# A change to a kernel

A Trainium2 kernel in raw Bass. Each change is traced through the code before it is run; then its result is given, and at the end why.

## The inputs

From the reference program:

~~~python
D_MODEL = 2048
BATCH = 1
SEQ = 512
DEPTH = 1
CHUNK = 64
Q_BLOCK = 128
D_MIX = D_MODEL
FOX_WIDTH = D_MIX // 2
GLA_WIDTH = D_MIX - FOX_WIDTH
FOX_HEAD_DIM = 128
FOX_HEADS = FOX_WIDTH // FOX_HEAD_DIM
GLA_HEADS = 4
GLA_DV = GLA_WIDTH // GLA_HEADS
GLA_DK = GLA_DV // 2
GLA_KEY_WIDTH = GLA_HEADS * GLA_DK
GLA_GATE_RANK = 16
GLA_GATE_TEMP = 16.0
D_FF = 4 * D_MODEL
N_MOD = 6
EPS = 1e-6
IN_SIZES = (FOX_WIDTH, FOX_WIDTH, FOX_WIDTH, FOX_HEADS,
            GLA_KEY_WIDTH, GLA_KEY_WIDTH, GLA_WIDTH, GLA_GATE_RANK, GLA_WIDTH)
IN_OFFSETS = tuple(int(o) for o in np.cumsum(IN_SIZES)[:-1])
D_IN_PROJ = int(sum(IN_SIZES))
kernel_name = "hymba_fox_gla_sandwich_adaln_block"
_drawn_inputs = setup_inputs
def setup_inputs(seed: int = 0) -> dict:
    key = jax.random.key(seed)
    ks = jax.random.split(key, 20)
    nrm = lambda k, shape, s: jax.random.normal(k, shape, jnp.float32) * s
    gain = lambda k, shape: 1.0 + nrm(k, shape, 0.02)
    L = DEPTH
    return {
        "x": nrm(ks[0], (BATCH, SEQ, D_MODEL), 1.0),
        "c": nrm(ks[1], (BATCH, D_MODEL), 1.0),
        "w_ada": nrm(ks[2], (L, D_MODEL, N_MOD * D_MODEL), 0.5 * D_MODEL ** -0.5),
        "b_ada": nrm(ks[3], (L, N_MOD * D_MODEL), 0.02),
        "g_pre_mix": gain(ks[4], (L, D_MODEL)),
        "g_post_mix": gain(ks[5], (L, D_MODEL)),
        "w_in": nrm(ks[6], (L, D_MODEL, D_IN_PROJ), D_MODEL ** -0.5),
        "b_fgate": 2.0 + nrm(ks[7], (L, FOX_HEADS), 0.1),
        "w_gla_a2": nrm(ks[8], (L, GLA_GATE_RANK, GLA_KEY_WIDTH), GLA_GATE_RANK ** -0.5),
        "b_gla_a2": nrm(ks[9], (L, GLA_KEY_WIDTH), 0.02),
        "g_fox_out": gain(ks[10], (L, FOX_HEADS, FOX_HEAD_DIM)),
        "g_gla_out": gain(ks[11], (L, GLA_HEADS, GLA_DV)),
        "w_out": nrm(ks[12], (L, D_MIX, D_MODEL), D_MIX ** -0.5),
        "g_pre_mlp": gain(ks[13], (L, D_MODEL)),
        "g_post_mlp": gain(ks[14], (L, D_MODEL)),
        "w_mlp_in": nrm(ks[15], (L, D_MODEL, D_FF), D_MODEL ** -0.5),
        "w_mlp_out": nrm(ks[16], (L, D_FF, D_MODEL), D_FF ** -0.5),
    }
def setup_inputs(seed=0):
    import zlib
    import numpy as np
    out = dict(_drawn_inputs(seed))
    spreads = {}
    factors = {'g_pre_mix': 6.624,
     'g_post_mix': 21.421,
     'b_fgate': 6.149,
     'b_gla_a2': 8.0,
     'g_fox_out': 200.0,
     'g_gla_out': 70.855,
     'g_pre_mlp': 84.828,
     'g_post_mlp': 106.097}
    for name, (base, spread) in spreads.items():
        noise = np.random.default_rng([zlib.crc32(name.encode()), seed]).standard_normal(out[name].shape)
        drawn = base * np.exp(spread * noise) if base else spread * noise
        out[name] = __import__('jax').numpy.asarray(drawn.astype(out[name].dtype))
    for name, factor in factors.items():
        out[name] = (out[name] * factor).astype(out[name].dtype)
    return out
~~~

## The kernel

This version passes the check below. Parts that the changes do not touch are left out, as marked.

~~~python
from contextlib import ExitStack
import numpy as np
import concourse.bass as bass
from concourse import mybir
F32 = mybir.dt.float32
F32R = mybir.dt.float32r
ALU = mybir.AluOpType
ACT = mybir.ActivationFunctionType
AX_X = mybir.AxisListType.X
P = 128
KIB = 1024
def build_block(nc, x, c, w_ada, b_ada, g_pre_mix, g_post_mix, w_in, b_fgate, w_gla_a2, b_gla_a2,
                g_fox_out, g_gla_out, w_out, g_pre_mlp, g_post_mlp, w_mlp_in, w_mlp_out, out):
    _, SEQ, D = x.shape
    KT = D // P
    TB = SEQ // P
    FOX_HEADS, FOX_DIM = g_fox_out.shape[1:]
    GLA_HEADS, GLA_DV = g_gla_out.shape[1:]
    RANK, GLA_KEYS = w_gla_a2.shape[1:]
    GLA_DK = GLA_KEYS // GLA_HEADS
    FOX_WIDTH = FOX_HEADS * FOX_DIM
    GLA_WIDTH = GLA_HEADS * GLA_DV
    D_FF = w_mlp_in.shape[2]
    CHUNK = 64
# ... lines 25 to 29 left out
    FF_COL = 3 * FOX_WIDTH
    GQ_COL = FF_COL + FOX_HEADS
    GK_COL = GQ_COL + GLA_KEYS
    GV_COL = GK_COL + GLA_KEYS
    GA_COL = GV_COL + GLA_WIDTH
    GR_COL = GA_COL + RANK
    TILES = 6
    FOX_GROUPS = FOX_HEADS // 2
# ... lines 38 to 41 left out
    MM_O = KT // 4
# ... lines 43 to 53 left out
    Q_GF = 1
# ... lines 55 to 60 left out
    F_COL = M_BLOCKS
    G_COL = F_COL + FOX_GROUPS
# ... lines 63 to 65 left out
    w_in_t = w_in[0].rearrange("(k p) n -> p k n", p=P)
# ... lines 67 to 69 left out
    with ExitStack() as ctx:
        base = 16512
        R_A = base
        R_B = R_A + 64 * KIB
        R_C = R_B + 32 * KIB
        R_G = R_C + 48 * KIB
        R_T = R_G + 12 * KIB
        R_AD = R_G + 32 * KIB
        R_GG = R_AD + 16 * KIB
# ... lines 79 to 109 left out
        wm_raw = at("wm_raw", [P, KT, 40], R_T + 8 * KIB)
        wm_hi = at("wm_hi", [P, KT, 40], R_GG, F32R)
        wm_lo = at("wm_lo", [P, KT, 40], R_G + 17 * KIB, F32R)
# ... lines 113 to 141 left out
        ag_bc_last = at("ag_bc_last", [P, 2, 512], R_B)
        ada0 = [at(f"ada0{u}", [P, KT, P], R_AD + 8 * KIB * u) for u in range(2)]
        gg = at("gg", [P, D], R_GG)
# ... lines 145 to 153 left out
        ones = small("ones", [P, P])
# ... lines 155 to 174 left out
        B_A2, B_GFOX, B_GGLA = 0, GLA_HEADS, GLA_HEADS + FOX_HEADS
        pair = [ctx.enter_context(nc.psum_tensor(f"pair{b}", [P, 2, 512], F32)) for b in range(4)]
        bank = [pair[b // 2][:, b % 2, :] for b in range(8)]
        BA, BB = bank[6], bank[7]
        cum_dram = nc.dram_tensor("cum_scratch", (FOX_HEADS, SEQ), F32, kind="Internal").ap()
        x1_dram = nc.dram_tensor("x1_scratch", (SEQ, D), F32, kind="Internal").ap()
        x1_t = x1_dram.rearrange("(t p) d -> p t d", p=P)
        hid_dram = nc.dram_tensor("hid_scratch", (FBS - 2, P, 14, 2 * HALF), F32, kind="Internal").ap()
        def sem(name):
            return ctx.enter_context(nc.semaphore(name))
        x_in = [sem(f"x_in{t}") for t in range(TB)]
# ... lines 186 to 192 stand in the diff
        bg_in = sem("bg_in")
        a2_in = sem("a2_in")
        cum_out = sem("cum_out")
# ... lines 196 to 217 left out
        wm_zero = sem("wm_zero")
        wm_hid = sem("wm_hid")
        wm_lod = sem("wm_lod")
# ... lines 221 to 227 left out
        am_sum = sem("am_sum")
        am_col = sem("am_col")
        ada_mul = [sem("ada_mul_act"), sem("ada_mul_pool")]
        ada_acc = [sem("ada_acc0"), sem("ada_acc1")]
        ada_sum = sem("ada_sum")
        ada_col = sem("ada_col")
# ... lines 234 to 244 left out
        fox_pv = sem("fox_pv")
        fox_out = sem("fox_out")
# ... lines 247 to 273 left out
        y_mul = sem("y_mul")
# ... lines 275 to 322 left out
        HID_SLOT = (0, 6, 2, 4, 5, 3, 1)
# ... lines 324 to 371 left out
        block = ctx.enter_context(nc.Block())
        @block.sync
        def _(sp):
# ... lines 375 to 377 left out
            def load_fox(r, mm, wait=True):
                if wait:
                    slot_free(r * MM_G + mm)
                dst = group_view(w_raw[mm % 2])
                for k in range(2):
                    src = w_in_t[:, 2 * mm + k, 0:3 * FOX_WIDTH].rearrange("p (s n) -> p s n", s=3)
# ... lines 384 to 387 left out
            def load_gla(h, mm):
                slot_free((FOX_GROUPS + h) * MM_G + mm)
                dst = group_view(w_raw[mm % 2])
                k = slice(2 * mm, 2 * mm + 2)
                for t, col, width in ((GQ, GQ_COL, GLA_DK), (GK, GK_COL, GLA_DK), (GV0, GV_COL, GLA_DV),
                                      (GR0, GR_COL, GLA_DV)):
                    sp.dma_start(dst[:, :, t * P:t * P + width],
                                 w_in_t[:, k, bass.ds(h * width + col, width)]).then_inc(w_in_s[mm % 2], 16)
# ... lines 396 to 409 left out
            def load_m2(u, role):
                dst = v_raw[raw_at[u][role]]
# ... lines 412 to 417 left out
            def load_hidden(o):
                q = hid_at[o]
                for h, block in enumerate(blocks_of(PAIR_OF[o // 7])):
                    src = hid_dram[block].rearrange("p (l s) n -> p l s n", l=2)[:, :, HID_SLOT[o % 7], :]
                    sp.dma_start(hid_part(hid_r[h], q).bitcast(F32), src).then_inc(hop_in[q], 16)
# ... lines 423 to 426 left out
            def load_ada(summed, col_a, col_b):
                for u, col in enumerate((col_a, col_b)):
                    sp.wait_ge(ada_acc[u], summed)
                    sp.dma_start(ada0[u][:, :, :], w_ada_t[:, :, bass.ds(col, P)]).then_inc(ada_in[u], 16)
            def load_f(f, i):
                sp.wait_ge(am_used, f * F_ITEMS + (F_USED + i - 1))
                for part, col in enumerate((SCALE_F, SHIFT_F)):
                    sp.dma_start(af_item[i % 2][:, :, part, :],
                                 w_ada_t[:, 2 * i:2 * i + 2, bass.ds(f * 512 + col, 512)]).then_inc(am_in[i % 2], 16)
            def load_g(h, i):
                sp.wait_ge(am_used, h * G_ITEMS + (G_USED + i - 1))
                for part in range(2):
                    k = 4 * i + 2 * part
                    sp.dma_start(ag_item[i % 2][:, 2 * part:2 * part + 2, :],
                                 w_ada_t[:, k:k + 2, bass.ds(h * 512 + GATE_M, 512)]).then_inc(am_in[i % 2], 16)
# ... lines 442 to 445 left out
            def load_gate(q, k, col, g_post):
                load_ada(q, k * 2 * P + col, k * 2 * P + col + P)
                sp.wait_ge(ada_col, q)
                sp.dma_start(bg_bc[:, 0, :], b_ada[0:1, bass.ds(k * 2 * P + col, 2 * P)].to_broadcast([P, 2 * P]))\
                    .then_inc(bg_in, 16)
                sp.dma_start(bg_bc[:, 1, :], g_post[0:1, bass.ds(k * 2 * P, 2 * P)].to_broadcast([P, 2 * P]))\
                    .then_inc(bg_in, 16)
            def load_am(n):
# ... lines 454 to 456 left out
                k = slice(2 * (n % 8), 2 * (n % 8) + 2)
                for part, col in enumerate((SCALE_M, SHIFT_M)):
                    sp.dma_start(am_item[n % 4][:, :, part, :], w_ada_t[:, k, col + cols:col + cols + 512])\
                        .then_inc(am_in[n % 4], 16)
# ... lines 461 to 466 stand in the diff
            load_am(1)
            load_x(2)
# ... lines 469 to 471 left out
            load_fox(0, 0, wait=False)
            load_am(8)
# ... lines 474 to 484 stand in the diff
            load_fox(0, MM_G - 1)
            def load_cumb(f):
                sp.wait_ge(ev_act, 3 * f + 1)
                for n in range(2):
                    sp.dma_start(cumb[n][:, :], cum_dram[bass.ds(2 * f + n, 1), :].to_broadcast([P, SEQ]))\
# ... lines 490 to 496 stand in the diff
                    if mm == 1:
                        sp.wait_ge(cum_out, 16)
                        load_cumb(r - 1)
                    for i in F_AT.get(mm, ()):
                        load_f(r - 1, i)
            for mm in range(MM_G):
                load_gla(0, mm)
                if mm == 0:
                    load_cumb(FOX_GROUPS - 1)
                for i in F_AT.get(mm, ()):
                    load_f(FOX_GROUPS - 1, i)
            with sp.Fori(0, GLA_HEADS - 1) as h:
                for mm in range(MM_G):
                    load_gla(h + 1, mm)
                    if mm == 0:
                        sp.wait_ge(ev_act, 3 * (FOX_GROUPS + h) + 1)
                        sp.dma_start(a2h[:, :], w_gla_a2[0, :, bass.ds(h * P, P)]).then_inc(a2_in, 16)
                    if mm in G_AT:
                        load_g(h, G_AT[mm])
                    if mm == 3:
                        sp.wait_ge(am_col, h + G_COL)
                        load_g_rows(h, ag_bc)
            sp.wait_ge(gla_z, GLA_HEADS - 1)
            sp.dma_start(a2h[:, :], w_gla_a2[0, :, (GLA_HEADS - 1) * P:GLA_HEADS * P]).then_inc(a2_in, 16)
# ... lines 521 to 534 stand in the diff
                    for t in range(TB):
                        sp.dma_start(x_res[:, t, :], x_t[:, t, :]).then_inc(xres_in[t], 16)
            for b in range(FBS):
                for mm in range(MM_O):
                    load_m1(b, mm)
                    if b % 2 == 0 and mm == 2:
                        load_gate(Q_GF + b // 2, b // 2, GATE_F, g_post_mlp)
                    if b and mm == MM_O - 1 and b - 1 < FBS - 2:
                        store_hidden(b - 1)
            for n, role in enumerate((B11, B22)):
                sp.wait_ge(ada_acc[n], Q_GF + FBS // 2)
# ... lines 546 to 601 left out
        def _(pe):
# ... lines 603 to 606 left out
            def group_steps(r, first, slot, misc_step=None):
                for k in range(KT):
# ... lines 609 to 619 left out
                    for b in range(TILES):
# ... lines 621 to 623 left out
                        last = split_mm(bank[b][:, :], (hi[:, cols], lo[:, cols]),
# ... lines 625 to 633 left out
            def f_columns(f):
                pe.wait_ge(am_used, f * F_ITEMS + (F_USED + F_ITEMS))
                for part in range(2):
                    for j in range(4):
# ... lines 638 to 646 stand in the diff
                pe.wait_ge(ada_acc[1], q + 1)
                pe.matmul(dst[:, 0:2 * P], ones[:, :], acc[:, :], start=True, stop=True).then_inc(ada_sum, 1)
            def fox_value(f, half):
# ... lines 650 to 652 left out
                else:
                    pe.wait_ge(am_col, f + F_COL)
                for t in range(TB):
                    last = pe.transpose((BB, BA)[half][:, t * P:t * P + P], grp[:, VA + half, t * P:t * P + P], ident[:, :])
# ... lines 657 to 666 left out
            def fox_slot(s, f):
# ... lines 668 to 671 left out
                if s % 3 == 2 and 5 <= s <= 26:
# ... lines 673 to 676 left out
                    else:
                        pe.wait_ge(fox_out, 9 * f + j)
# ... lines 679 to 681 left out
                if s % 3 == 1 and 7 <= s <= 28:
# ... lines 683 to 690 left out
                    last.then_inc(fox_pv, 1)
                if s == 31:
                    pe.wait_ge(fox_out, 9 * f + 8)
                    fox_out_transpose(f, 7).then_inc(fox_pv, 1)
# ... lines 695 to 701 stand in the diff
                    pe.wait_ge(a2_in, 16 * (h + 1))
                    pe.wait_ge(fox_out, 9 * FOX_GROUPS)
                    pe.wait_ge(fox_max, 8 * FOX_GROUPS)
                    pe.wait_ge(am_col, h + G_COL)
                    pe.matmul(BA[:, :], a2h[:, :], ga_t[:, :], start=True, stop=True).then_inc(gla_z, 1)
# ... lines 707 to 717 left out
                if s in (10, 13):
# ... lines 719 to 722 left out
                    for n in range(4):
                        t, rows = (n + 4 * (s == 13)) // 2, slice(CHUNK * (n % 2), CHUNK * (n % 2) + CHUNK)
# ... lines 725 to 727 left out
                if s in (16, 17):
                    if s == 16:
                        pe.wait_ge(gla_state, 2 * h + 2)
                    for n in range(4):
                        ch = n + 4 * (s == 17)
                        rows = slice(CHUNK * (n % 2), CHUNK * (n % 2) + CHUNK)
                        last = pe.matmul((BA, BB)[s - 16][rows, (n // 2) * GLA_DV:(n // 2 + 1) * GLA_DV],
# ... lines 735 to 737 left out
                if s in (23, 24):
                    if s == 23:
                        pe.wait_ge(gla_norm, h + 1)
                    half = s - 23
                    for t in range(TB):
# ... lines 743 to 751 stand in the diff
            pe.wait_ge(rows_in, 16 * 9)
            pe.transpose(bank[5][:, 0:6 * KT], rows_a[:, :], ident[0:6 * KT, 0:6 * KT])
            pe.transpose(bank[5][:, 128:148], rows_b[:, :], ident[0:20, 0:20]).then_inc(rows_tr, 1)
            for k in range(KT):
# ... lines 756 to 760 left out
                for t in range(TB):
                    last = pe.transpose(bank[k % TILES][:, t * P:t * P + P], x_raw[:, t, k * P:k * P + P], ident[:, :])
                last.then_inc(x_tr, 1)
            def start_slot(s):
                if s == 0:
                    pe.wait_ge(xt_act, KT)
                if s % 8 == 0:
                    block = s // 8
                    pe.wait_ge(am_used, 8 * (block + 1))
                    if block:
                        pe.wait_ge(am_col, block)
                    for part in range(2):
                        for j in range(4):
                            last = pe.matmul(BA[:, 4 * part + j:4 * part + j + 1],
                                             am_acc[block % 2][:, part, j * P:j * P + P], ones[:, 0:1],
# ... lines 776 to 784 stand in the diff
                    last.then_inc(misc_sum, 1)
            group_steps(0, True, start_slot, misc_step)
            def fox_slots(f):
# ... lines 788 to 793 left out
            def first_fox_slot(s):
                if s == 0:
                    pe.wait_ge(cum_ready, 1)
                    for t in range(TB):
                        last = pe.transpose(BA[:, t * FOX_HEADS:(t + 1) * FOX_HEADS],
# ... lines 799 to 809 left out
            def out_steps(cg):
# ... lines 811 to 815 left out
                for k, t in steps:
                    s, m = (k // 4) % 2, M_OUT + cg * MM_O + k // 4
# ... lines 818 to 823 left out
                    if k == 0:
                        if cg == 0:
                            pe.wait_ge((ev_act, ev_dve)[t % 2], GROUPS * 3 - 2 + t // 2)
                        elif cg == 1:
                            pe.wait_ge(ev_act, GROUPS * 3)
# ... lines 829 to 837 stand in the diff
                    if k == KT - 1 and t < TB - 1:
# ... lines 839 to 846 stand in the diff
                if k >= 4:
                    pe.wait_ge(mod_tmp, KT + k - 3)
                for t in range(TB):
                    last = pe.transpose(bank[4 + k % 4][:, t * P:t * P + P], y[:, t, k * P:k * P + P], ident[:, :])
# ... lines 851 to 853 left out
            pe.wait_ge(y_mul, CG * TB)
            for k in range(4):
                x1_transpose(k)
            def mlp_in(b):
# ... lines 858 to 860 left out
                for k, t in steps:
# ... lines 862 to 868 left out
                    if k == 0:
# ... lines 870 to 873 left out
                        if b and b % 2 == 0 and t == 3:
                            pe.wait_ge(ada_col, Q_GF + b // 2)
# ... lines 876 to 888 left out
            for i, (n, h) in enumerate(halves):
# ... lines 890 to 898 left out
                if u and first and h == 0:
                    done, count = hid_arrived(o)
                    pe.wait_ge(done, count)
                if h == 0:
                    if u == 0:
                        pe.wait_ge(h_relu, 4 * LAST + (4 if psum_of(u, p) == Q else 0))
                    if u == 0 and p == P3:
                        pe.wait_ge(ada_col, Q_GF + FBS // 2)
# ... lines 907 to 930 left out
        def _(act):
            def split_hi(m, arrived, n, view=slice(0, 2048)):
                act.wait_ge(w_in_s[n], arrived)
                act.wait_ge(w_used, m - 1)
                act.activation(w_hi[n][:, view], w_raw[n][:, view], ACT.Copy).then_inc(hi_done, 1)
# ... lines 936 to 938 left out
            def evict_group(r, scaled):
                for b in range(0, TILES, 2):
                    act.wait_ge(tile_sum, r * (TILES - 1) + b + 1)
                    act.activation(grp[:, b, :], bank[b][:, :], ACT.Copy,
                                   scale=FOX_DIM ** -0.5 if scaled and b == QA else 1.0).then_inc(ev_act, 1)
            def ada_times_c(q, half):
                if half == 0:
                    act.wait_ge(ada_in[0], 16 * (q - Q_GF + 1))
# ... lines 947 to 951 left out
            def fox_tiles_free(f):
                act.wait_ge(fox_qk, 8 * f + 8)
                act.wait_ge(fox_v_tr, 2 * f + 2)
# ... lines 955 to 959 left out
            def fox_slot(s, f):
# ... lines 961 to 980 left out
                if s % 3 == 0 and 6 <= s <= 27:
# ... lines 982 to 984 left out
                    if j:
                        act.wait_ge(fox_pv, 9 * f + j)
                    act.activation(prob_t[:, 0:n], BB[:, 0:n], ACT.Copy).then_inc(fox_p_tok, 1)
            def fox_bias(f, j):
# ... lines 989 to 991 left out
                act.activation(bias[:, 0:(i + 1) * P], cumb[j // TB][:, 0:(i + 1) * P], ACT.Identity,
                               scale=-1.0, bias=cumq[:, i, bass.ds(head, 1)]).then_inc(fox_bias_ready, 1)
            def gla_slot(s, h):
                if s == 2:
                    act.wait_ge(gla_abs, h + 1)
                    act.activation(g_e[:, :], g_e[:, :], ACT.Exp)
                    act.drain()
                    act.activation(g_e[:, :], g_e[:, :], ACT.Ln, bias=1.0).then_inc(gla_ln, 1)
                if s in (2, 4):
                    half = s // 2 - 1
                    act.wait_ge(gla_v_tr, 2 * h + s // 2)
                    act.activation(gv_tok[:, :, half * P:half * P + P],
                                   BB[:, :].rearrange("p (t d) -> p t d", t=TB), ACT.Copy).then_inc(gla_v_tok, 1)
                if s == 5:
                    act.wait_ge(gla_cum, h + 1)
                    act.activation(g_dif[:, :, :], g_dif[:, :, :], ACT.Exp, scale=1.0 / GATE_TEMP)
                    act.activation(decay[:, :], g_cum[:, :, CHUNK - 1], ACT.Exp, scale=1.0 / GATE_TEMP)\
                        .then_inc(gla_decay, 1)
                    act.activation(sig, grp[:, GR0:GR1 + 1, :], ACT.Exp, scale=-1.0).then_inc(gla_sig_e, 1)
                if s == 8:
                    act.wait_ge(gla_k_tr, h + 1)
                    act.activation(kd_tok[:, :, :], BA[:, :].rearrange("p (t d) -> p t d", t=TB), ACT.Copy)\
                        .then_inc(gla_k_tok, 1)
                if s in (17, 18):
                    n = s - 17
                    act.wait_ge(gla_o, 2 * h + n + 1)
                    act.activation(g_o[:, 2 * n:2 * n + 2, :],
                                   (BA, BB)[n][:, :].rearrange("p (t d) -> p t d", t=2), ACT.Copy,
                                   scale=GLA_DK ** -0.5).then_inc(gla_o_tok, 1)
            def as_rows(dst, src):
                act.dma_start(dst, src.rearrange("o (k p) -> (o k) p", p=P)).then_inc(rows_in, 16)
# ... lines 1023 to 1032 left out
            def scale_x(t):
                act.wait_ge(x_rstd, t + 1)
                act.activation(x_raw[:, t, :], x_raw[:, t, :], ACT.Copy, scale=rstd[:, t:t + 1]).then_inc(xn_ready, 1)
# ... lines 1036 to 1043 left out
            for k in range(KT):
                act.wait_ge(x_tr, k + 1)
                act.activation(xn_t[:, k, :], bank[k % TILES][:, :], ACT.Copy).then_inc(xt_act, 1)
            def first_hi(m):
                act.wait_ge(w_in_s[m], arrived_group(0, m))
                act.activation(w_hi[m][:, NARROW], w_raw[m][:, NARROW], ACT.Copy).then_inc(hi_done, 1)
            def modulate(k):
                act.wait_ge(am_col, k // 4 + 1)
                act.activation(in_tmp[:, k, :], xn_t[:, k, :], ACT.Identity, scale=mod_a[:, k:k + 1],
                               bias=mod_b[:, k:k + 1]).then_inc(mod_tmp, 1)
                act.wait_ge(mod_tmp, k + 1)
# ... lines 1055 to 1063 stand in the diff
                if k % 2 and 3 <= k < KT - 1:
                    mm = (k + 1) // 2
                    split_hi(mm, arrived_group(0, mm), mm % 2, NARROW)
# ... lines 1067 to 1071 left out
            evict_group(0, True)
# ... lines 1073 to 1075 left out
            act.activation(cumq[:, :, :], BA[:, 0:TB * FOX_HEADS].rearrange("p (t h) -> p t h", t=TB), ACT.Copy)\
                .then_inc(cumq_ready, 1)
            act.wait_ge(cumq_ready, 1)
            def cat_half(k):
                if k < 12:
                    act.wait_ge(w_used, (GROUPS - 1) * MM_G + k // 2 + 1)
                    if k == 0:
                        act.wait_ge(fox_out, 9 * FOX_GROUPS)
                    if k >= FOX_HEADS:
                        act.wait_ge(gla_cat, k + 1 - FOX_HEADS)
                act.activation(in_hi[:, k, :], cat[:, k, :], ACT.Copy).then_inc(cat_hi, 1)
# ... lines 1087 to 1111 left out
            act.wait_ge(gla_cat, 2 * (GLA_HEADS - 1))
            for k in (KT - 4, KT - 3):
                cat_half(k)
            for s in range(2 * KT):
# ... lines 1116 to 1118 left out
                if s == 27:
                    for k in (KT - 2, KT - 1):
                        act.wait_ge(gla_cat, 2 * GLA_HEADS - KT + k + 1)
                        cat_half(k)
            def square_y(cg, t):
                if t < TB - 1:
                    act.wait_ge(y_sum, cg * (TB - 1) + t + 1)
                else:
                    act.wait_ge(w_used, M_OUT + cg * MM_O + MM_O)
# ... lines 1128 to 1149 left out
            act.activation(y[:, 0, :], x_res[:, 0, :], ACT.Copy, scale=rstd[:, 4:5]).then_inc(xn2_ready, 1)
# ... lines 1151 to 1160 left out
            for k in range(KT):
# ... lines 1162 to 1166 left out
                act.activation(in_hi[:, k, :], in_tmp[:, k, :], ACT.Copy).then_inc(mod_hi, 1)
# ... lines 1168 to 1170 left out
            def hidden(b):
# ... lines 1172 to 1174 left out
                for t in range(4):
                    if t < 3:
                        act.wait_ge(h_sum, 3 * b + t + 1)
                    else:
                        act.wait_ge(w_used, M_MLP + b * MM_O + MM_O)
# ... lines 1180 to 1189 left out
                act.activation(hr[:, 0:3, :], hf[:, 7:10, :], ACT.Copy).then_inc(h_hi, 1)
# ... lines 1191 to 1193 left out
                act.activation(hr[:, 3:7, :], hf[:, 10:14, :], ACT.Copy).then_inc(h_hi, 1)
# ... lines 1195 to 1212 left out
            def raw_ready(u, p, h):
                if p in (P1, P3, P2):
                    done, count = raw_arrived(u, {P1: B11, P3: B22, P2: B21}[p])
                    act.wait_ge(done, count)
# ... lines 1217 to 1233 left out
            def square_out(k):
                t, cg, done, count = SQUARES[k]
                act.wait_ge(done, count)
                if k >= 4:
                    act.wait_ge(o_sq, k - 3)
                part = (y_t2, y_t1)[t // 2][:, t % 2, cg, :]
# ... lines 1240 to 1243 left out
            SQUARES = []
# ... lines 1245 to 1249 left out
            t, cg, done, count = SQUARES[-1]
            SQUARES[-1] = (t, cg, done, count + 1)
            def split_operand(i):
# ... lines 1253 to 1261 left out
                act.activation(v_op[i % 4][:, 0, :], raw_of(u, p)[:, h, :], ACT.Copy).then_inc(v_hi, 1)
# ... lines 1263 to 1274 left out
        def _(dve):
# ... lines 1276 to 1280 left out
            def evict_group(r, scaled, tiles=slice(1, TILES, 2)):
                for b in range(TILES)[tiles]:
                    if b < TILES - 1:
                        dve.wait_ge(tile_sum, r * (TILES - 1) + b + 1)
                    else:
                        dve.wait_ge(w_used, r * MM_G + MM_G)
                    if scaled and b == QB:
                        dve.tensor_scalar(grp[:, b, :], bank[b][:, :], FOX_DIM ** -0.5, None, ALU.mult)\
                            .then_inc(ev_dve, 1)
                    else:
                        dve.tensor_copy(grp[:, b, :], bank[b][:, :]).then_inc(ev_dve, 1)
            def fox_tiles_free(f):
                dve.wait_ge(fox_qk, 8 * f + 8)
                dve.wait_ge(fox_v_tr, 2 * f + 2)
# ... lines 1295 to 1299 left out
            def ada_reduce(q, u):
                if u == 0:
                    dve.wait_ge(ada_sum, q)
                dve.wait_ge(ada_mul[u], q - Q_GF + 1)
                dve.tensor_reduce(acc[:, u * P:(u + 1) * P], ada0[u][:, :, :].rearrange("p k n -> p n k"),
                                  AX_X, ALU.add).then_inc(ada_acc[u], 1)
            def f_columns(f):
                dve.wait_ge(am_sum, f + (F_COL + 1))
# ... lines 1308 to 1311 left out
                dve.tensor_tensor(scale, scale, cols_a[:, bass.ds(f * 4 + C_GPRE2, 4)], ALU.mult).then_inc(am_col, 1)
# ... lines 1313 to 1324 left out
            def g_item(h, i, half):
                dve.drain()
                if half == 0:
                    dve.wait_ge(am_in[i % 2], h * (32 * G_ITEMS // 2) + (G_IN + 32 * (i // 2 + 1)))
                total = gg[:, bass.ds(h * 512, 512)]
                for kk in (2 * half, 2 * half + 1):
                    k = 4 * i + kk
                    item, c_k = ag_item[i % 2][:, kk, :], c_act[:, k:k + 1]
                    if kk % 2:
                        dve.drain()
                    if k:
                        last = dve.scalar_tensor_tensor(total, item, c_k, total, ALU.mult, ALU.add)
                    else:
# ... lines 1338 to 1348 stand in the diff
                dve.wait_ge(bg_in, 32 * (GLA_HEADS + k + 1))
                dve.wait_ge(ada_sum, q + 1)
                part = gg[:, bass.ds(k * 2 * P, 2 * P)]
                dve.tensor_tensor(part, src[:, 0:2 * P], bg_bc[:, 0, :], ALU.add)
                dve.drain()
                dve.tensor_tensor(part, part, bg_bc[:, 1, :], ALU.mult).then_inc(ada_col, 1)
            F_AT = {s: divmod(n, 2) for n, s in enumerate((0, 1, 2, 4, 5, 8, 10, 11, 13, 14, 16, 17, 20, 22, 23, 26))}
            G_AT = {s: divmod(n, 2) for n, s in enumerate((2, 5, 9, 11, 15, 17, 19, 23))}
            def fox_slot(s, f):
                if s % 3 == 0 and 3 <= s <= 24:
                    j = s // 3 - 1
                    n = (j % TB + 1) * P
                    diag = slice(n - P, n)
# ... lines 1362 to 1372 left out
                if s % 3 == 1 and 7 <= s <= 28:
# ... lines 1374 to 1377 left out
                    dve.wait_ge(fox_pv, 9 * f + j + 1)
                    if j:
                        fox_store(f, j - 1)
                    dve.tensor_scalar(f_o[:, :], BB[:, 0:P], row_inv[:, j:j + 1], None, ALU.mult).then_inc(fox_out, 1)
# ... lines 1382 to 1384 left out
                if s in F_AT:
                    f_item(f, *F_AT[s])
                if s % 3 == 2 and 8 <= s <= 29:
# ... lines 1388 to 1405 stand in the diff
                    dve.tensor_scalar(g_z[:, :], BA[:, :], cols_b[:, bass.ds(h + B_A2, 1)], None, ALU.add)
                    dve.drain()
                    dve.scalar_tensor_tensor(g_e[:, :], g_z[:, :], -1.0, g_z[:, :], ALU.mult, ALU.min).then_inc(gla_abs, 1)
                if s == 3:
                    dve.wait_ge(gla_ln, h + 1)
                    dve.scalar_tensor_tensor(g_z[:, :], g_z[:, :], 0.0, g_e[:, :], ALU.min, ALU.subtract)
# ... lines 1412 to 1415 left out
                    dve.tensor_tensor(g_dif[:, :, :], g_cum[:, :, CHUNK - 1:CHUNK].to_broadcast([P, NCH, CHUNK]),
                                      g_cum[:, :, :], ALU.subtract).then_inc(gla_cum, 1)
# ... lines 1418 to 1457 left out
                if s in (24, 25):
                    half = s - 24
                    dve.drain()
                    dve.wait_ge(gla_o_tr, 2 * h + half + 1)
# ... lines 1462 to 1471 stand in the diff
            dve.reciprocal(c_act[:, :], c_act[:, :])
            dve.drain()
            dve.tensor_tensor(c_act[:, :], c_act[:, :], BB[:, 0:KT], ALU.mult).then_inc(c_ready, 1)
            dve.drain()
            def add_am(n):
                block, i = n // 8, n % 8
                total = am_acc[block % 2][:, :, :]
                dve.wait_ge(am_in[n % 4], 32 * (n // 4 + 1))
                if i == 0 and block >= 2:
                    dve.wait_ge(am_sum, block - 1)
# ... lines 1482 to 1499 left out
            def modulated_lo(k, n):
                dve.wait_ge(mod_hi, n + 1)
                dve.tensor_tensor(in_lo[:, k, :], in_tmp[:, k, :], in_hi[:, k, :].bitcast(F32),
                                  ALU.subtract).then_inc(mod_lo, 1)
            def first_lo(m):
                dve.wait_ge(hi_done, m + 1)
                dve.tensor_tensor(w_lo[m][:, NARROW], w_raw[m][:, NARROW], w_hi[m][:, NARROW].bitcast(F32),
                                  ALU.subtract).then_inc(lo_done, 1)
            def mod_columns_m(block):
# ... lines 1509 to 1511 left out
                dve.wait_ge(am_sum, block + 1)
                dve.tensor_tensor(mod_b[:, k], BA[:, 4:8], col(C_SHM), ALU.add)
                dve.tensor_tensor(mod_a[:, k], BA[:, 0:4], col(C_SCM), ALU.add)
                dve.drain()
                dve.tensor_tensor(mod_a[:, k], mod_a[:, k], col(C_GPRE), ALU.mult).then_inc(am_col, 1)
            for n in range(2, 8):
                add_am(n)
            for block in range(KT // 4):
                mod_columns_m(block)
                if block == 0:
                    first_lo(0)
                else:
                    split_lo(2 * block, 0, NARROW)
                n = 8 * block + 8
                more = block < KT // 4 - 1
                modulated_lo(4 * block, 4 * block)
# ... lines 1528 to 1536 stand in the diff
                    add_am(n + 2)
                if block == 0:
                    first_lo(1)
                else:
                    split_lo(2 * block + 1, 1, NARROW)
                modulated_lo(4 * block + 2, 4 * block + 2)
                if more:
                    add_am(n + 3)
                modulated_lo(4 * block + 3, 4 * block + 3)
                if more:
                    for i in range(4, 9 if block < KT // 4 - 2 else 8):
# ... lines 1548 to 1562 left out
            dve.tensor_tensor_scan(f_z[32:40, :], ones[32:40, 0:1].to_broadcast([8, SEQ]), f_a[32:40, :], 0.0,
                                   ALU.mult, ALU.add).then_inc(cum_ready, 1)
            evict_group(0, True, slice(5, 6))
            def cat_half(k):
                dve.wait_ge(cat_hi, k + 1)
                dve.tensor_tensor(in_lo[:, k, :], cat[:, k, :], in_hi[:, k, :].bitcast(F32),
                                  ALU.subtract).then_inc(cat_lo, 1)
            CAT_AT = {4 * (k // 2 + 1) + 2 + k % 2: k for k in range(12)}
            def group(r, work, last=False):
                for s in range(4 * MM_G):
                    work(s)
                    if last and s in CAT_AT:
                        cat_half(CAT_AT[s])
                    if s % 4 == 0 and (s // 4 + 1 < MM_G or not last):
# ... lines 1577 to 1587 stand in the diff
                    split_lo(M_OUT, 0)
                gla_tiles_free(h)
                evict_group(h + (FOX_GROUPS + 1), False)
            with dve.Fori(0, GLA_HEADS - 2) as h:
                gla_group(h)
            gla_group(GLA_HEADS - 2, last=True)
# ... lines 1594 to 1607 stand in the diff
                dve.tensor_tensor(y[:, t, cols], bank[4 * (cg % 2) + t][:, :], gg[:, cols], ALU.mult).then_inc(y_mul, 1)
            def scale_x1(t):
                dve.wait_ge(x1_rstd, t + 1)
                dve.tensor_scalar(y[:, t, :], x_res[:, t, :], rstd[:, 4 + t:5 + t], None, ALU.mult)\
                    .then_inc(xn2_dve, 1)
            for cg in range(CG):
# ... lines 1614 to 1621 stand in the diff
            for t in range(TB):
                dve.wait_ge(y_sq, (CG - 1) * TB + t + 1)
                dve.tensor_reduce(ss4[:, t:t + 1], ss[:, t * CG:(t + 1) * CG], AX_X, ALU.add).then_inc(y_gate, 1)
# ... lines 1625 to 1628 left out
                for half in range(2 if t == TB - 1 else 1):
                    cols = slice(half * D // 2, (half + 1) * D // 2) if t == TB - 1 else slice(0, D)
# ... lines 1631 to 1649 left out
            def hidden(b):
# ... lines 1651 to 1657 left out
                dve.tensor_tensor(hf[:, 13, :], hf[:, 9, :], hf[:, 11, :], ALU.subtract).then_inc(h_comb, 1)
                dve.wait_ge(h_comb, b + 1)
                for part, (a, z) in enumerate(((0, 3), (3, 7))):
                    dve.wait_ge(h_hi, 2 * b + part + 1)
                    dve.tensor_tensor(hr[:, 7 + a:7 + z, :], hf[:, 7 + a:7 + z, :], hr[:, a:z, :].bitcast(F32),
                                      ALU.subtract).then_inc(h_lo, 1)
# ... lines 1664 to 1679 left out
            def split_operand(i):
# ... lines 1681 to 1683 left out
                dve.tensor_tensor(v_op[i % 4][:, 1, :], raw_of(u, p)[:, h, :],
                                  v_op[i % 4][:, 0, :].bitcast(F32), ALU.subtract).then_inc(v_lo, 1)
            def b12_sums(u, third):
                q = raw_at[u]
                if third:
                    done, count = raw_arrived(u, B22)
                    dve.wait_ge(done, count)
                    dve.wait_ge(t_dve, 2 * u + 1)
                    dve.tensor_tensor(v_raw[q[B12]][:, :, :], v_raw[q[B22]][:, :, :], v_raw[q[B12]][:, :, :],
                                      ALU.subtract).then_inc(t_dve, 1)
                else:
                    done, count = raw_arrived(u, B12)
                    dve.wait_ge(done, count)
                    dve.wait_ge(v_lo, product_end(7 * u + P1))
                    dve.tensor_tensor(v_raw[q[B11]][:, :, :], v_raw[q[B11]][:, :, :], v_raw[q[B12]][:, :, :],
                                      ALU.subtract).then_inc(t_dve, 1)
            def seam_sum(h):
                q = raw_at[0]
                done, count = raw_arrived(0, B22)
                dve.wait_ge(done, count)
# ... lines 1704 to 1706 left out
            def add_product(n):
                u, p = n // 7, n % 7
                c11, c12, c21, c22 = quarters(unit_at[u][1])
                src = pair[psum_of(u, p)]
# ... lines 1711 to 1721 left out
                elif p == P2 and u == 0:
# ... lines 1723 to 1725 left out
                    dve.sem_inc(ev_q, 1)
# ... lines 1727 to 1741 left out
                else:
                    for tt in range(2):
                        dve.tensor_tensor(c21[:, tt, :], src[:, tt, :], c21[:, tt, :], ALU.add).then_inc(ev_q, 1)
# ... lines 1745 to 1792 left out
            for t in range(2):
                dve.wait_ge(o_sq, 15 + t)
                total(t)
                part = y_t2[:, t, 1, :]
# ... lines 1797 to 1803 left out
        def _(pool):
# ... lines 1805 to 1808 left out
            def ada_second(q):
                pool.wait_ge(ada_in[1], 16 * (q - Q_GF + 1))
# ... lines 1811 to 1819 left out
            pool.memset(wm_raw[:, :, :], 0.0).then_inc(wm_zero, 1)
# ... lines 1821 to 1859 left out
            pool.wait_ge(ada_col, Q_GF + FBS // 2)
            def b22_sums(u):
                q = raw_at[u]
                if u == 0:
                    pool.wait_ge(t_seam, 2)
                    pool.sem_inc(t_pool, 1)
                else:
                    pool.wait_ge(t_dve, 2 * u + 1)
                    done, count = raw_arrived(u, B22)
                    pool.wait_ge(done, count)
# ... lines 1870 to 1914 left out
~~~

## The check

Each version is built for the chip and then run in the instruction-level simulator with its race detector on. The run must end, and the outputs must be finite and agree with the reference within bounds. A version can fail by a data race, a semaphore race, a deadlock, NaN or inf, wrong values, a read of memory that it has not written, or a refusal by the build. The simulator fills memory that was never written with NaN and refuses most reads of bytes that still belong to an earlier tile. The race detector takes semaphore waits and drains, with what follows from them, as order. Queue order serves between TensorE's matmuls and transposes, except in the row-tile case below; on another engine it does not order a compute instruction's write after an earlier compute instruction's read, whatever the distance. It also counts as data races, when nothing orders them, two engines on one PSUM bank and 32-partition quadrant, reads included; two matmuls from different row tiles of one tiling mode into one bank and quadrant; and two Pool instructions in which different Q7 cores both read or both write the same 16 partitions, the cores being counted from each operand's start partition. A wait on an engine's compute instruction covers its earlier compute instructions. Most reads of SBUF or PSUM bytes last written under another tensor's name are refused, padding included.

## Change 1, to the kernel above

~~~diff
--- before.py
+++ after.py
@@ -186,7 +186,7 @@
         rows_in = sem("rows_in")
         c_in = sem("c_in")
         bfg_in = sem("bfg_in")
-        wm_in = sem("wm_in")
+        wm_in = [sem("wm_in0"), sem("wm_in1")]
         w_in_s = [sem("w_in0"), sem("w_in1")]
         ada_in = [sem(f"ada_in{u}") for u in range(2)]
         am_in = [sem(f"am_in{s}") for s in range(4)]
@@ -461,6 +461,11 @@
             def load_x(t):
                 sp.dma_start(x_raw[:, t, :], x_t[:, t, :]).then_inc(x_in[t], 16)
             sp.dma_start(rows_c[:, :], c[0:1, :].rearrange("o (k p) -> (o k) p", p=P)).then_inc(c_in, 16)
+            def load_wm(k):
+                if k == 0:
+                    sp.wait_ge(wm_zero, 1)
+                sp.dma_start(wm_raw[:, k, 0:RANK], w_in_t[:, k, GA_COL:GA_COL + RANK]).then_inc(wm_in[k // 8], 16)
+                sp.dma_start(wm_raw[:, k, 32:32 + FOX_HEADS], w_in_t[:, k, FF_COL:FF_COL + FOX_HEADS]).then_inc(wm_in[k // 8], 16)
             load_am(0)
             load_x(0)
             load_x(1)
@@ -474,11 +479,9 @@
             load_fox(0, 1, wait=False)
             for n in range(9, 32):
                 load_am(n)
-                if n == 11:
-                    sp.wait_ge(wm_zero, 1)
-                    sp.dma_start(wm_raw[:, :, 0:RANK], w_in_t[:, :, GA_COL:GA_COL + RANK]).then_inc(wm_in, 16)
-                    sp.dma_start(wm_raw[:, :, 32:32 + FOX_HEADS], w_in_t[:, :, FF_COL:FF_COL + FOX_HEADS])\
-                        .then_inc(wm_in, 16)
+                if n < 25:
+                    load_wm(n - 9)
+                if n == 25:
                     sp.dma_start(b_fg[32:40, :], b_fgate.rearrange("o h -> h o")).then_inc(bfg_in, 16)
                 if n >= 13 and n % 4 == 1:
                     load_fox(0, (n - 5) // 4)
@@ -490,7 +493,6 @@
                         .then_inc(cumb_in, 16)
             F_AT = {0: (0,), 1: (1,), 3: (2, 3), 4: (4,), 5: (5,), 6: (6,), 7: (7,)}
             G_AT = {0: 0, 1: 1, 4: 2, 5: 3}
-            G_AT_LAST = {0: (0,), 1: (1,), 3: (2, 3)}
             with sp.Fori(1, FOX_GROUPS) as r:
                 for mm in range(MM_G):
                     load_fox(r, mm)
@@ -521,14 +523,14 @@
             for cg in range(CG):
                 for mm in range(MM_O):
                     load_out(cg, mm)
-                    if cg == 0:
-                        for i in G_AT_LAST.get(mm, ()):
+                    if cg < 2 and mm == 3:
+                        for i in range(2 * cg, 2 * cg + 2):
                             load_g(GLA_HEADS - 1, i)
                     if cg == 0 and mm == 1:
                         sp.wait_ge(cat_hi, 4)
                         sp.wait_ge(cat_lo, 4)
                         load_g_rows(GLA_HEADS - 1, ag_bc_last)
-                if cg == 1:
+                if cg == 2:
                     sp.wait_ge(am_col, G_COL + GLA_HEADS)
                     sp.wait_ge(cat_hi, KT)
                     sp.wait_ge(cat_lo, KT)
@@ -638,9 +640,9 @@
                         last = pe.matmul(BA[:, 4 * part + j:4 * part + j + 1], af_acc[:, part, j * P:j * P + P],
                                          ones[:, 0:1], start=True, stop=True)
                 last.then_inc(am_sum, 1)
-            def g_rows(h):
+            def g_rows(h, dst):
                 pe.wait_ge(am_used, h * G_ITEMS + (G_USED + G_ITEMS))
-                pe.matmul(BA[:, :], ones[:, :], gg[:, bass.ds(h * 512, 512)], start=True, stop=True).then_inc(am_sum, 1)
+                pe.matmul(dst[:, :], ones[:, :], gg[:, bass.ds(h * 512, 512)], start=True, stop=True).then_inc(am_sum, 1)
             MISC_AT = [()] * 5 + [(2 * n, 2 * n + 1) for n in range(5)] + [(k,) for k in range(10, KT)]
             def ada_rows(q, dst):
                 pe.wait_ge(ada_acc[0], q + 1)
@@ -695,7 +697,7 @@
             def fox_out_transpose(f, j):
                 pe.wait_ge(fox_norm, 8 * f + j + 1)
                 return pe.transpose(BB[:, P:2 * P], f_o[:, :], ident[:, :])
-            def gla_slot(s, h):
+            def gla_slot(s, h, last_head=False):
                 if s == 0:
                     pe.wait_ge(ev_act, 3 * (h + FOX_GROUPS) + 3)
                     pe.wait_ge(ev_dve, 3 * (h + FOX_GROUPS) + 3)
@@ -743,9 +745,9 @@
                         last = pe.transpose((BA, BB)[half][:, t * P:t * P + P],
                                             g_o[:, t, half * P:half * P + P], ident[:, :])
                     last.then_inc(gla_o_tr, 1)
-                if s == 28:
+                if s == 28 and not last_head:
                     pe.wait_ge(gla_cat, 2 * h + 1)
-                    g_rows(h)
+                    g_rows(h, BA)
             pe.wait_ge(consts, 1)
             pe.wait_ge(c_in, 16)
             pe.transpose(BB[:, 0:KT], rows_c[:, :], ident[0:KT, 0:KT]).then_inc(c_tr, 1)
@@ -776,9 +778,9 @@
                                              start=True, stop=True)
                     last.then_inc(am_sum, 1)
             def misc_step(k):
-                if k == 0:
-                    pe.wait_ge(wm_hid, 1)
-                    pe.wait_ge(wm_lod, 1)
+                if k % 8 == 0:
+                    pe.wait_ge(wm_hid, k // 8 + 1)
+                    pe.wait_ge(wm_lod, k // 8 + 1)
                 last = split_mm(BB[0:40, :], (wm_hi[:, k, :], wm_lo[:, k, :]), (in_hi[:, k, :], in_lo[:, k, :]),
                                 k == 0, k == KT - 1)
                 if k == KT - 1:
@@ -829,9 +831,10 @@
                             pe.wait_ge(ev_dve, GROUPS * 3)
                             if t >= 2:
                                 pe.wait_ge(gla_cat, 2 * GLA_HEADS)
-                                pe.wait_ge(am_col, G_COL + GLA_HEADS)
                         else:
                             pe.wait_ge(y_mul, (cg - 2) * TB + t + 1)
+                            if cg == 2 and t == TB - 1:
+                                pe.wait_ge(am_col, G_COL + GLA_HEADS)
                     cols = slice(t * P, t * P + P)
                     last = split_mm(bank[4 * (cg % 2) + t][:, :], (in_hi[:, k, cols], in_lo[:, k, cols]), (hi, lo),
                                     k == 0, k == KT - 1)
@@ -839,8 +842,11 @@
                         last.then_inc(y_sum, 1)
                     if t == TB - 1 and k % 4 == 3:
                         last.then_inc(w_used, 1)
+                    if cg == 1 and k == KT - 2 and t == 0:
+                        pe.wait_ge(y_mul, TB)
+                        g_rows(GLA_HEADS - 1, bank[3])
                     if cg == 0 and t % 2 == 1:
-                        gla_slot(2 * k + t // 2, GLA_HEADS - 1)
+                        gla_slot(2 * k + t // 2, GLA_HEADS - 1, True)
             for cg in range(CG):
                 out_steps(cg)
             def x1_transpose(k):
@@ -1055,9 +1061,10 @@
                 act.activation(in_hi[:, k, :], in_tmp[:, k, :], ACT.Copy).then_inc(mod_hi, 1)
             first_hi(0)
             for k in range(KT):
-                if k == 4:
-                    act.wait_ge(wm_in, 32)
-                    act.activation(wm_hi[:, :, :], wm_raw[:, :, :], ACT.Copy).then_inc(wm_hid, 1)
+                if k in (4, 8):
+                    part = slice(2 * k - 8, 2 * k)
+                    act.wait_ge(wm_in[k // 4 - 1], 256)
+                    act.activation(wm_hi[:, part, :], wm_raw[:, part, :], ACT.Copy).then_inc(wm_hid, 1)
                 modulate(k)
                 if k == 1:
                     first_hi(1)
@@ -1338,11 +1345,11 @@
                         last = dve.tensor_scalar(total, item, c_k, None, ALU.mult)
                 if half == 1:
                     last.then_inc(am_used, 1)
-            def g_rows(h, rows):
+            def g_rows(h, src, rows):
                 dve.wait_ge(am_sum, h + (G_COL + 1))
                 dve.wait_ge(bg_in, 32 * (h + 1))
                 part = gg[:, bass.ds(h * 512, 512)]
-                dve.tensor_tensor(part, BA[:, :], rows[:, 0, :], ALU.add)
+                dve.tensor_tensor(part, src[:, :], rows[:, 0, :], ALU.add)
                 dve.drain()
                 dve.tensor_tensor(part, part, rows[:, 1, :], ALU.mult).then_inc(am_col, 1)
             def gate_row(q, k, src):
@@ -1388,18 +1395,21 @@
                     j = (s - 8) // 3
                     dve.wait_ge(fox_rstd, 8 * f + j + 1)
                     dve.tensor_scalar(f_o[:, :], f_o[:, :], f_r[:, j:j + 1], None, ALU.mult).then_inc(fox_norm, 1)
-                if s == 31:
-                    dve.wait_ge(fox_pv, 9 * f + 9)
-                    fox_store(f, 7).then_inc(fox_out, 1)
-                    dve.drain()
                 if s == 30:
                     f_columns(f)
+            def fox_end(f, scaled):
+                fox_tiles_free(f)
+                evict_group(f + 1, scaled, slice(1, 4, 2))
+                dve.wait_ge(fox_pv, 9 * f + 9)
+                fox_store(f, 7).then_inc(fox_out, 1)
+                evict_group(f + 1, scaled, slice(5, 6))
+                dve.drain()
             def fox_store(f, j):
                 i, head = j % TB, 2 * f + j // TB
                 return dve.tensor_scalar(cat[:, bass.ds(head, 1), i * P:i * P + P].rearrange("p o n -> p (o n)"),
                                          BB[:, P:2 * P], cols_b[:, bass.ds(head + B_GFOX, 1)], None, ALU.mult)
             SIG_AT, SIG_MUL = (14, 21), 22
-            def gla_slot(s, h, rows):
+            def gla_slot(s, h, rows=None):
                 if s == 0:
                     dve.drain()
                     dve.wait_ge(gla_z, h + 1)
@@ -1462,10 +1472,10 @@
                     row = cat[:, bass.ds(h * 2 + (FOX_HEADS + half), 1), :].rearrange("p o n -> p (o n)")
                     dve.scalar_tensor_tensor(row, (BA, BB)[half][:, :], cols_b[:, bass.ds(h * 2 + (B_GGLA + half), 1)],
                                              sig[:, half, :], ALU.mult, ALU.mult).then_inc(gla_cat, 1)
-                if s in G_AT:
+                if rows and s in G_AT:
                     g_item(h, *G_AT[s])
-                if s == 29:
-                    g_rows(h, rows)
+                if rows and s == 29:
+                    g_rows(h, BA, rows)
             dve.wait_ge(ce_ready, 1)
             dve.tensor_scalar(c_act[:, :], c_act[:, :], 1.0, None, ALU.add)
             dve.drain()
@@ -1528,9 +1538,10 @@
                 modulated_lo(4 * block + 1, 4 * block + 1)
                 if block == 0:
                     add_am(n)
-                if block == 1:
-                    dve.wait_ge(wm_hid, 1)
-                    dve.tensor_tensor(wm_lo[:, :, :], wm_raw[:, :, :], wm_hi[:, :, :].bitcast(F32), ALU.subtract)\
+                if block in (1, 2):
+                    part = slice(8 * block - 8, 8 * block)
+                    dve.wait_ge(wm_hid, block)
+                    dve.tensor_tensor(wm_lo[:, part, :], wm_raw[:, part, :], wm_hi[:, part, :].bitcast(F32), ALU.subtract)\
                         .then_inc(wm_lod, 1)
                 if more:
                     add_am(n + 1)
@@ -1577,11 +1588,9 @@
                         split_lo(r * MM_G + (s // 4 + 1), (s // 4 + 1) % 2, NARROW)
             with dve.Fori(1, FOX_GROUPS) as r:
                 group(r, lambda s: fox_slot(s, r - 1))
-                fox_tiles_free(r - 1)
-                evict_group(r, True)
+                fox_end(r - 1, True)
             group(FOX_GROUPS, lambda s: fox_slot(s, FOX_GROUPS - 1))
-            fox_tiles_free(FOX_GROUPS - 1)
-            evict_group(FOX_GROUPS, False)
+            fox_end(FOX_GROUPS - 1, False)
             def gla_group(h, last=False):
                 group(h + (FOX_GROUPS + 1), lambda s: gla_slot(s, h, ag_bc), last)
                 if last:
@@ -1594,14 +1603,12 @@
             for k in (KT - 4, KT - 3):
                 cat_half(k)
             for s in range(2 * KT):
-                gla_slot(s, GLA_HEADS - 1, ag_bc_last)
-                if s % 8 == 2 and s // 8 + 1 < MM_O:
+                gla_slot(s, GLA_HEADS - 1)
+                if s % 8 == 3 and s // 8 + 1 < MM_O:
                     split_lo(M_OUT + s // 8 + 1, (s // 8 + 1) % 2)
                 if s == 27:
                     cat_half(KT - 2)
                     cat_half(KT - 1)
-            for count in (ada_acc[0], ada_acc[1], ada_sum, ada_col):
-                dve.sem_inc(count, Q_GF)
             def gain_y(cg, t):
                 dve.wait_ge(y_sq, cg * TB + t + 1)
                 cols = slice(cg * 512, cg * 512 + 512)
@@ -1614,8 +1621,16 @@
                 if cg:
                     for mm in range(2, MM_O):
                         split_lo(M_OUT + cg * MM_O + mm, mm % 2)
+                        if cg == 1:
+                            for i in (2 * mm - 4, 2 * mm - 3):
+                                g_item(GLA_HEADS - 1, i, 0)
+                                g_item(GLA_HEADS - 1, i, 1)
                 if cg < CG - 1:
                     split_lo(M_OUT + cg * MM_O + MM_O, 0)
+                    if cg == 1:
+                        g_rows(GLA_HEADS - 1, bank[3], ag_bc_last)
+                        for count in (ada_acc[0], ada_acc[1], ada_sum, ada_col):
+                            dve.sem_inc(count, Q_GF)
                     for t in range(TB):
                         gain_y(cg, t)
                     split_lo(M_OUT + cg * MM_O + MM_O + 1, 1)
~~~

### Trace

1. The diff, hunk by hunk.
 - `wm_in` becomes two semaphores.
 - `load_wm(k)` issues two DMAs per k into `wm_raw`, at n = 9..24. `b_fg` moves to n = 25.
 - `G_AT_LAST` goes; last-head `load_g` items 0,1 go to cg 0 mm 3, and 2,3 to cg 1 mm 3. The `x_res` load moves to cg 2.
 - PE `g_rows` takes a destination. The last head uses `bank[3]` at cg 1, k 14, t 0.
 - `misc_step` waits twice. The `am_col` wait moves to cg 2, t 3.
 - ACT and DVE split `wm_hi`/`wm_lo` in halves.
 - DVE `fox_end` puts the last `fox_store` between the evictions of tiles 3 and 5.
 - The last-head `g_item` and `g_rows`, and the four `sem_inc(count, Q_GF)`, move into cg 1. A `split_lo` moves from s%8==2 to 3.

2. `wm_in` counts. k = 0..7 gives 8 × 2 × 16 = 256 on `wm_in[0]`, and k = 8..15 gives 256 on `wm_in[1]`. ACT waits for 256, the full total, so no partial DMA count can satisfy it. The memset zeros between columns 16 and 32 are covered: SP waits `wm_zero` before k 0, and every later DMA follows that wait. ACT slices at k = 4 and 8 are 0:8 and 8:16; DVE slices at blocks 1 and 2 are the same. PE at misc k 0 and 8 waits for 1 and 2.

3. Can ACT at k = 4 starve? `load_wm(7)` follows `load_am(16)`, which on four slots needs item 12 consumed. DVE block 0 adds items 8..11 and then 12..16, needing `modulated_lo` 0..3, which ACT supplies before k 4. `load_fox(0, 2)` at n = 13 needs slot 0 split by `first_hi(0)`/`first_lo(0)`, the first before ACT's k loop and the second in block 0. No cycle here.

4. The same for k = 8. `load_wm(15)` follows `load_am(24)`, which needs item 20. DVE block 1 adds 17..19 and then 20..24 after `modulated_lo(7)`, and ACT has passed k 7. On the way, n = 17 needs group 1 split (`first_lo(1)`), and n = 21 needs group 2: hi at ACT k = 3, lo at the start of block 1. That follows `mod_columns_m(1)`, which needs PE `start_slot(8)`, before PE's k = 4. ACT's `split_hi(4)` at k = 7 needs PE through k = 5, where misc k 0,1 needs `wm_lod` 1, made in block 1 after `modulated_lo(5)`. PE misc k 8 comes at step k = 9 by `MISC_AT`; DVE makes `wm_lod` 2 after `modulated_lo(9)`. This closes too.

5. `fox_end`. Tiles 1,3 then 5 keep `ev_dve` in the old order and count. Could eviction before the store deadlock? PE at s = 31 waits `fox_out` 9f+8, given by s = 28, and `fox_norm` 8f+8, given by s = 29. Neither depends on the evictions.

6. Could PE overwrite BB before the late store reads it? The store waits `fox_pv` 9f+9. For GLA, PE waits `ev_dve` +3 and `fox_out` 9*FOX_GROUPS. For the next fox pair, `fox_value(f, 0)` writes BB, and its half-0 wait stands in left-out lines. A wait on `fox_out` 9f or on the third `ev_dve` would still cover the store; one on an earlier `ev_dve` would not. The printed lines do not decide it. The half-1 wait on `am_col` does protect BA from `f_columns`.

7. Last-head gate items. SP cg 1 mm 3: item 2 goes into slot 0 after item 0 is used, and item 3 after item 1. DVE uses 0,1 after splitting mm 2, and 2,3 after mm 3. `load_out(1, 3)` is issued before `load_g` 2, so DVE's mm 3 split does not wait on SP's blocked item. `mm = 2` gives (0,1), `mm = 3` gives (2,3). The `am_in` thresholds remain valid, each slot receiving its loads in the same order. `g_item` drains between dependent sums.

8. PE at cg 1, k 14, t 0 waits `y_mul` 4 and all four items. `gain_y(0, 0..3)` is in DVE's cg 0, and the items follow the split of mm 3, which needs PE use of mm 1 only. PE already passed k = 7. DVE then runs `split_lo(M_OUT + 8, 0)` before `g_rows`; that may await PE, but PE's own conditions are already met. No cycle.

9. `bank[3]`: cg 1 accumulates in banks 4..7, so the `start=True` clear, which the Trainium skill's PSUM page puts over bank and quadrants, spoils no open group. ACT's read of bank 3 precedes `y_sq` 4, which `gain_y(0, 3)` awaited before `y_mul` 4. cg 2, t 3 reuses bank 3 after `am_col >= G_COL + GLA_HEADS`, incremented by the last DVE op of `g_rows`, whose bank read lies before a drain.

10. Does removal of the `am_col` wait at cg 1 expose BA? The last head no longer writes gate rows to BA, and banks 6,7 still wait `gla_cat` 2*GLA_HEADS, which follows the final BA/BB reads.

11. `gg`: `gain_y(0..2)` read columns below 1536, and the items write 1536..2047. `gain_y(3, t)` reads the new row on DVE itself. The Trainium skill's VectorE page warns that DRAIN flushes alone do not make this safe. The chain `am_col` → PE cg 2 t 3 → cg 3 matmuls → ACT square → `y_sq` → DVE orders it.

12. `ag_bc_last` sits at R_B. The `x_res` DMA now waits at cg 2 for `am_col` and both cat counts, keeping rows alive through the later `g_rows`. The ada sem increments follow `g_rows`, so `load_ada` cannot overwrite gate items early. Addresses of `ag_item`, `y` and the square's scratch are left out; the longer life of `ag_item` rests on them.

13. The `split_lo` after s = 3, 11, 19 serves PE at s = 8, 16, 24. Slot 3 waits `gla_ln`, which needs early PE, ACT and DVE slots. `if rows` sees a tensor handle or None and selects as intended.

14. Every printed wait balances. The riskiest new access is the last gate row in `bank[3]`, closed by `pe.wait_ge(y_mul, TB)` before it and `pe.wait_ge(am_col, G_COL + GLA_HEADS)` after it. Residual risk is the unseen half-0 wait and the unseen addresses. The forecast is a pass.

Verdict before the run: it passes the check (chance of passing: 77 in 100).

### Result

The version passed the check. It also gave the right result on a Trainium2 chip.

## Why change 1 passed

A near version failed with a semaphore race:

~~~text
SemaphoreRace: Activation (I-11796) waits for semaphore $107 wm_in >= 256, which can be met by SP (I-226) (incremented it to 176), SP (I-227) (incremented it to 192), SP (I-231) (incremented it to 208), SP (I-232) (incremented it to 224), SP (I-236) (incremented it to 240), SP (I-237) (incremented it to 256) and also by SP (I-236) (incremented it to 240), SP (I-237) (incremented it to 256), SP (I-241) (incremented it to 272), SP (I-242) (incremented it to 288), SP (I-252) (incremented it to 304), SP (I-253) (incremented it to 320): on hardware the wait may pass after either.
~~~

From that version to this one:

~~~diff
--- before.py
+++ after.py
@@ -187,5 +187,5 @@
         c_in = sem("c_in")
         bfg_in = sem("bfg_in")
-        wm_in = sem("wm_in")
+        wm_in = [sem("wm_in0"), sem("wm_in1")]
         w_in_s = [sem("w_in0"), sem("w_in1")]
         ada_in = [sem(f"ada_in{u}") for u in range(2)]
@@ -465,6 +465,6 @@
                 if k == 0:
                     sp.wait_ge(wm_zero, 1)
-                sp.dma_start(wm_raw[:, k, 0:RANK], w_in_t[:, k, GA_COL:GA_COL + RANK]).then_inc(wm_in, 16)
-                sp.dma_start(wm_raw[:, k, 32:32 + FOX_HEADS], w_in_t[:, k, FF_COL:FF_COL + FOX_HEADS]).then_inc(wm_in, 16)
+                sp.dma_start(wm_raw[:, k, 0:RANK], w_in_t[:, k, GA_COL:GA_COL + RANK]).then_inc(wm_in[k // 8], 16)
+                sp.dma_start(wm_raw[:, k, 32:32 + FOX_HEADS], w_in_t[:, k, FF_COL:FF_COL + FOX_HEADS]).then_inc(wm_in[k // 8], 16)
             load_am(0)
             load_x(0)
@@ -1064,5 +1064,5 @@
                 if k in (4, 8):
                     part = slice(2 * k - 8, 2 * k)
-                    act.wait_ge(wm_in, 64 * k)
+                    act.wait_ge(wm_in[k // 4 - 1], 256)
                     act.activation(wm_hi[:, part, :], wm_raw[:, part, :], ACT.Copy).then_inc(wm_hid, 1)
                 modulate(k)
~~~

The place most easily broken is the half-wise wait for the `wm_raw` columns. `load_wm(k)` issues two DMAs of 16 each, so eight k give 8 × 2 × 16 = 256. ACT waits `act.wait_ge(wm_in[k // 4 - 1], 256)` at k = 4 and k = 8, and `.then_inc(wm_in[k // 8], 16)` puts k 0..7 on `wm_in0` and k 8..15 on `wm_in1`. Each wait therefore asks for everything its semaphore ever gets, and no other set of increments can meet it.

The near version counted both halves on one `wm_in` and waited `64 * k`, which is 256 at k = 4 and 512 at k = 8. The message shows the wait for 256 met by SP increments up to 256, or also by later ones reaching 272 to 320. Those later ones belong to k = 8 and 9, issued while earlier DMAs can still be in flight.

The rule stands in the message and in the Trainium skill's DMA page: DMAs sharing a semaphore finish on engines independently, so a later DMA's increments can fill the count before an earlier one has landed. ACT could then read columns of the first half that had not arrived. A semaphore per half removes that. The version also gave the right result on the chip; the near version on a chip is not run.

The trace in hindsight. The forecast was right. Step 2 decided it: 256 on each semaphore is the full total, so a partial count cannot serve. Step 6 rested on a left-out wait in `fox_value` for half 0, and steps 12 and 14 on left-out addresses; the pass in the simulator's race detector settles for the check that the late `fox_store` from BB and the longer life of `ag_item` are ordered in this version. The `bank[3]` reasoning of steps 8 and 9 agrees with the pass.

To carry over. When one bulk DMA wait is cut into partial waits over several DMAs on one semaphore, check whether DMAs of a later part can increment it without being ordered after the earlier wait or after the increments that wait counts; if so, each part needs such an order or its own semaphore, waited at its full total.
